# A change to a kernel

A Trainium2 kernel in raw Bass. Each change is traced through the code before it is run; then its result is given, and at the end why.

## The inputs

From the reference program:

~~~python
D_MODEL = 1024
BATCH = 1
SEQ = 2048
DEPTH = 1
CHUNK = 64
N_META = 16
HEAD_DIM = 64
A_HEADS = 8
A_KV_HEADS = 2
A_WINDOW = 128
A_WINDOW_CHUNKS = A_WINDOW // CHUNK
B_HEADS = 8
B_KV_RANK = 128
IDX_HEADS = 8
IDX_DIM = 64
TOPK_MAX = 256
B_Q_BLOCK = 64
D_FF = -(-8 * D_MODEL // (3 * 256)) * 256
DEEPNORM_ALPHA = (2 * DEPTH) ** 0.25
DEEPNORM_BETA = (8 * DEPTH) ** -0.25
A_Q = A_HEADS * HEAD_DIM
A_KV = A_KV_HEADS * HEAD_DIM
B_Q = B_HEADS * HEAD_DIM
IN_COLS = (A_Q, A_KV, A_KV, B_Q, B_KV_RANK, IDX_HEADS * IDX_DIM, IDX_DIM, IDX_HEADS, 2 * D_MODEL)
IN_WIDTH = sum(IN_COLS)
kernel_name = "hybrid_swa_sink_dsa_gated_deepnorm"
_drawn_inputs = setup_inputs
def setup_inputs(seed: int = 0) -> dict:
    key = jax.random.key(seed)
    ks = jax.random.split(key, 24)
    def nrm(k, shape, scale):
        return jax.random.normal(k, shape, jnp.float32) * scale
    beta = DEEPNORM_BETA
    return {
        "x": nrm(ks[0], (BATCH, SEQ, D_MODEL), 1.0),
        "meta_tokens": nrm(ks[1], (N_META, D_MODEL), 1.0),
        "ln0_g": 1.0 + nrm(ks[2], (D_MODEL,), 0.02),
        "ln0_b": nrm(ks[3], (D_MODEL,), 0.02),
        "w_in": nrm(ks[4], (DEPTH, D_MODEL, IN_WIDTH), D_MODEL ** -0.5),
        "b_gate": nrm(ks[5], (DEPTH, 2 * D_MODEL), 0.02),
        "kv_norm_g": 1.0 + nrm(ks[6], (DEPTH, B_KV_RANK), 0.02),
        "w_uk": nrm(ks[7], (DEPTH, B_HEADS, B_KV_RANK, HEAD_DIM), B_KV_RANK ** -0.5),
        "w_uv": nrm(ks[8], (DEPTH, B_HEADS, B_KV_RANK, HEAD_DIM), B_KV_RANK ** -0.5),
        "k_idx_g": 1.0 + nrm(ks[9], (DEPTH, IDX_DIM), 0.02),
        "k_idx_b": nrm(ks[10], (DEPTH, IDX_DIM), 0.02),
        "sinks": nrm(ks[11], (DEPTH, A_HEADS), 0.5),
        "w_o_a": nrm(ks[12], (DEPTH, A_Q, D_MODEL), A_Q ** -0.5 * beta),
        "w_o_b": nrm(ks[13], (DEPTH, B_Q, D_MODEL), B_Q ** -0.5 * beta),
        "w_out": nrm(ks[14], (DEPTH, D_MODEL, D_MODEL), D_MODEL ** -0.5 * beta),
        "ln1_g": 1.0 + nrm(ks[15], (DEPTH, D_MODEL), 0.02),
        "ln1_b": nrm(ks[16], (DEPTH, D_MODEL), 0.02),
        "w_ff_gate": nrm(ks[17], (DEPTH, D_MODEL, D_FF), D_MODEL ** -0.5),
        "w_ff_up": nrm(ks[18], (DEPTH, D_MODEL, D_FF), D_MODEL ** -0.5),
        "w_ff_down": nrm(ks[19], (DEPTH, D_FF, D_MODEL), D_FF ** -0.5 * beta),
        "ln2_g": 1.0 + nrm(ks[20], (DEPTH, D_MODEL), 0.02),
        "ln2_b": nrm(ks[21], (DEPTH, D_MODEL), 0.02),
    }
def setup_inputs(seed=0):
    import zlib
    import numpy as np
    out = dict(_drawn_inputs(seed))
    spreads = {}
    factors = {'meta_tokens': 8.0,
     'b_gate': 8.0,
     'kv_norm_g': 8.0,
     'k_idx_g': 5.134,
     'k_idx_b': 6.364,
     'sinks': 8.0,
     'ln1_g': 2.748,
     'ln1_b': 2.729,
     'ln2_g': 2.953,
     'ln2_b': 2.749}
    for name, (base, spread) in spreads.items():
        noise = np.random.default_rng([zlib.crc32(name.encode()), seed]).standard_normal(out[name].shape)
        drawn = base * np.exp(spread * noise) if base else spread * noise
        out[name] = __import__('jax').numpy.asarray(drawn.astype(out[name].dtype))
    for name, factor in factors.items():
        out[name] = (out[name] * factor).astype(out[name].dtype)
    return out
~~~

## The kernel

This version passes the check below. Parts that the changes do not touch are left out, as marked.

~~~python
from contextlib import ExitStack
import concourse.bass as bass
from concourse import mybir
ALU = mybir.AluOpType
ACT = mybir.ActivationFunctionType
AX = mybir.AxisListType.X
F32 = mybir.dt.float32
F32R = mybir.dt.float32r
I32 = mybir.dt.int32
BF16 = mybir.dt.bfloat16
P = 128
D = 1024
KT = D // P
SEQ = 2048
META = 16
L = SEQ + META
CHUNK = 64
HEADS = 8
DH = 64
# ... lines 20 to 22 left out
GROUP = 512
NG = SEQ // GROUP
TPG = GROUP // P
ALPHA = 2.0 ** 0.25
PAD = CHUNK
LP = L + PAD
BIG = 1e37
MARK = -3e38
R_QA, R_KA, R_VA, R_QB, R_CB, R_QI, R_KI, R_WI, R_GATE = 0, 512, 640, 768, 1280, 1408, 1920, 1984, 2048
SPLIT_CHUNKS = 16
GATE_COL = 1992
FIRST_CHUNKS, KEY_CHUNKS = [4, 5, 10, 15, 11, 12, 13, 14], 4
# ... lines 35 to 37 left out
MANTISSA = 23
EXPONENTS = [64, 32, 16, 8, 4, 2, 1]
ROUNDS = len(EXPONENTS) + 1 + MANTISSA
TILES = SEQ // P
STEPS = TILES * HEADS
WH = WA // 2
PT = 4
IDX_AHEAD = 4 * HEADS
LATE = TILES // 2 - 2
LATE_STEPS = {LATE: 37, LATE + 1: 71}
FIRST_STEP, LAST_STEP = -IDX_AHEAD - 7, max(HEADS * (2 * LATE - 2) + 10, STEPS - IDX_AHEAD + 1)
# ... lines 49 to 56 left out
class Scope(ExitStack):
# ... lines 58 to 64 left out
    def sem(self, name):
        self.all_sems.append(self.enter_context(self.nc.semaphore(f"{self.tag}_{name}")))
        return self.all_sems[-1]
# ... lines 68 to 73 left out
def make_identity(nc, pool, ident, ready):
    pool.memset(ident[:, :], 0.0)
    pool.drain()
    pool.affine_select(out=ident[:, :], in_=ident[:, :], compare_op=ALU.not_equal, fill=1.0, base=0,
                       pattern=[[-1, P]], channel_multiplier=1).then_inc(ready, 1)
def width(t):
    return META + P * (t + 1)
def blocks(t):
    many = -(-width(t) // 1024)
# ... lines 83 to 92 stand in the diff
        index = width(m // HEADS) + 200 if 0 <= m < STEPS else 0
        tally = 2 * width(2 * q + 2) + 3200 if 0 <= q < LATE - 1 else 0
# ... lines 95 to 101 stand in the diff
        m = n + IDX_AHEAD + 4
# ... lines 103 to 118 stand in the diff
def pieces_in(n):
    return [divmod(p, KT) for p in PIECE_STEPS.get(n, [])]
# ... lines 121 to 124 left out
def project_and_select(nc, x, meta_tokens, ln0_g, ln0_b, w_in, b_gate, kv_norm_g, k_idx_g, k_idx_b, h0, proj, v_nat, h_kept, c_kept, dist_kept, late_score, w_uk, wuk_t):
    c_nat_kept, c_hi_kept, c_lo_kept = c_kept
    with Scope(nc, "pj") as s:
        h_hi, h_lo = [s.sb(f"h_hi{u}", [P, KT, GROUP], F32R) for u in range(2)], [s.sb(f"h_lo{u}", [P, KT, GROUP], F32R) for u in range(2)]
        ident = s.sb("ident", [P, P])
        raw = [s.sb(f"raw{u}", [P, KT, P]) for u in range(2)]
        first_hi, first_lo = s.sb("first_hi", [P, KT, P], F32R), s.sb("first_lo", [P, KT, P], F32R)
        id_ready = s.sem("id_ready")
        first_loaded = s.sems("first_loaded")
        of_units = (s.sems("w_loaded"), s.sem("hi_ready"), s.sem("lo_ready"), s.sem("acc_ready"), s.sem("acc_copied"), s.sems("stored", 3), s.sems("h_loaded"),
                    s.sem("g_loaded"), s.sem("key_loaded"), s.sem("nat_ready"), s.sem("square_ready"), s.sem("var_ready"), s.sem("rstd_ready"),
                    s.sem("norm_ready"), s.sem("back_ready"), s.sem("key_hi"), s.sem("key_lo"), s.sem("v_stored"), s.sems("n_stored"), s.sems("c_stored"))
        of_search = (s.sem("iota_ready"), s.sem("scale_ready"), s.sem("wi_loaded"), s.sem("wi_ready"), s.sem("widx_ready"), s.sem("qi_loaded"), s.sem("qi_hi"), s.sem("qi_lo"),
                     s.sem("idx_ready"), s.sem("rel_ready"), s.sem("rel_free"), s.sem("idx_done"), s.sems("count_ready"), s.sems("sign_ready"),
                     s.sems("cand_ready"), s.sems("kth_ready"), s.sem("fix_ready"), s.sem("fix_counted"), s.sem("dist_ready"), s.sem("dist_stored"))
        def columns(chunk):
            first = chunk * P if chunk < SPLIT_CHUNKS else chunk * P - (R_GATE - GATE_COL)
            return w_in[0].rearrange("(k p) c -> p k c", p=P)[:, :, first:first + P]
        with Scope(nc, "ln") as a:
            xt = [a.sb(f"x{u}", [P, D]) for u in range(2)]
            spare = [late_score[1][:, c // 2, c % 2 * D:c % 2 * D + D] for c in range(4)] + [late_score[0][:, c, 0:D] for c in range(2)]
            raws = [t[:, :, :] for t in raw] + [t.rearrange("p (k c) -> p k c", k=KT) for t in spare]
            hm_hi, hm_lo = a.sb("hm_hi", [P, KT, META], F32R), a.sb("hm_lo", [P, KT, META], F32R)
            held_hi = [a.sb(f"held_hi{c}", [P, KT, P], F32R) for c in range(len(FIRST_CHUNKS))]
            held_lo = [a.sb(f"held_lo{c}", [P, KT, P], F32R) for c in range(len(FIRST_CHUNKS))]
            hb = [a.sb(f"h{v}", [P, D]) for v in range(3)]
            gain, shift = a.sb("gain", [P, D]), a.sb("shift", [P, D])
# ... lines 152 to 155 left out
            half_ln = a.sb("half", [P, 1])
            part = [late_score[0][:, c, D:D + GROUP] for c in range(2)] + [wuk_t[:, :, :].rearrange("p j c -> p (j c)")]
# ... lines 158 to 164 stand in the diff
            turned_ready, hi_ready, lo_ready = a.sem("turned_ready"), a.sem("hi_ready"), a.sem("lo_ready")
            held_hi_ready, held_lo_ready = a.sem("held_hi_ready"), a.sem("held_lo_ready")
            acc_ready, acc_copied = a.sem("acc_ready"), a.sem("acc_copied")
            part_stored, kept_stored = a.sems("part_stored", 3), a.sems("kept_stored")
# ... lines 169 to 183 stand in the diff
                return 0 if g == NG else META + g * GROUP
            with nc.Block() as block:
                @block.sync
                def _(sp):
# ... lines 188 to 191 left out
                        sp.dma_start(xt[i % 2][0:n, :], meta_tokens if r is None else x[0, r:r + P, :]).then_inc(x_loaded[i % 2], 16)
                    def store(i):
# ... lines 194 to 199 stand in the diff
                        sp.wait_ge(acc_copied, k + 1)
                        sp.dma_start(proj[row:row + P, col:col + width_of(g)], part[k % 3][:, 0:width_of(g)]).then_inc(part_stored[k % 3], 16)
                    def keep(g):
                        sp.wait_ge(lo_ready, ready_at(g))
# ... lines 204 to 212 stand in the diff
                        sp.dma_start(v_nat[0:PAD, half_cols * 64:half_cols * 64 + 64], zeros[0:PAD, 0:PAD]).then_inc(zero_stored, 16)
                    done = 0
# ... lines 215 to 231 stand in the diff
                            keep(1)
                    for k in range(done, len(SUMS)):
                        store_sum(k)
                    for g in range(2):
                        sp.wait_ge(kept_stored[g], 32)
                    for v in range(3):
                        sp.wait_ge(h_stored[v], 16 * len(range(v, NT, 3)))
                        sp.wait_ge(part_stored[v], 16 * len(range(v, len(SUMS), 3)))
                @block.gpsimd
                def _(pool):
                    make_identity(nc, pool, ident, id_ready)
                    pool.memset(half_ln[:, :], -0.5)
                    pool.memset(zeros[:, 0:PAD], 0.0).then_inc(zero_ready, 1)
# ... lines 245 to 249 left out
                    def add_shift(i):
                        n = TOKENS[i][1]
                        pool.wait_ge(scaled, i + 1)
                        pool.tensor_tensor(hb[i % 3][0:n, :], hb[i % 3][0:n, :], shift[0:n, :], ALU.add).then_inc(h_ready, 1)
                        pool.drain()
# ... lines 255 to 261 stand in the diff
                            pool.wait_ge(held_hi_ready, c + 1)
                            pool.tensor_tensor(held_lo[c][:, :, :], raws[c], f32(held_hi[c][:, :, :]), ALU.subtract).then_inc(held_lo_ready, 1)
                    add_shift(NT - 1)
                    pool.wait_ge(next_hi_ready, 1)
                    pool.tensor_tensor(first_lo[:, :, :], raw[0][:, :, :], f32(first_hi[:, :, :]), ALU.subtract).then_inc(next_lo_ready, 1)
                @block.vector
                def _(dve):
                    def statistics(i):
# ... lines 270 to 279 left out
                        if i >= 3:
# ... lines 281 to 287 stand in the diff
                        n = TOKENS[i][1]
                        dve.wait_ge(hi_ready, i + 1)
                        dve.tensor_tensor(split_of(h_lo, hm_lo, i), turned[i % 2][:, :, 0:n], f32(split_of(h_hi, hm_hi, i)), ALU.subtract).then_inc(lo_ready, 1)
                    for i in range(NT):
# ... lines 292 to 294 left out
                    low_part(NT - 2)
                    low_part(NT - 1)
                @block.tensor
                def _(pe):
# ... lines 299 to 318 left out
                    done = 0
# ... lines 320 to 327 left out
                def _(act):
                    def hold(c):
                        act.wait_ge(w_loaded[c], 16)
                        act.activation(held_hi[c][:, :, :], raws[c], ACT.Copy).then_inc(held_hi_ready, 1)
                    def scale(i):
                        n, u = TOKENS[i][1], i % 2
                        act.wait_ge(centered, i + 1)
                        act.wait_ge(rstd_ready, i + 1)
                        act.activation(hb[i % 3][0:n, :], hb[i % 3][0:n, :], ACT.Copy, scale=rstd[u][0:n, :]).then_inc(scaled, 1)
                    def high_part(i):
                        n, g = TOKENS[i][1], i // TPG
                        act.wait_ge(turned_ready, i + 1)
                        if g in (2, 3):
                            act.wait_ge(acc_ready, NF * (g - 1))
                            act.wait_ge(kept_stored[g - 2], 32)
                        act.activation(split_of(h_hi, hm_hi, i), turned[i % 2][:, :, 0:n], ACT.Copy).then_inc(hi_ready, 1)
                    def copy_sum(k):
                        n = width_of(SUMS[k][0])
                        act.wait_ge(acc_ready, k + 1)
                        if k >= 3:
                            act.wait_ge(part_stored[k % 3], 16 * (k // 3))
# ... lines 349 to 370 stand in the diff
            row = [a.sb(f"row{v}", [P, GROUP]) for v in range(3)]
            bias_rows = a.sb("bias_rows", [SPLIT_CHUNKS, P])
            ki_hi = a.sb("ki_hi", [P, L], F32R)
            kg, bias, stats, mean_var = a.sb("kg", [P, DH]), a.sb("bias", [P, SPLIT_CHUNKS]), a.sb("stats", [P, 6]), a.sb("mv", [P, 2])
            square, var_eps = a.sb("square", [P, 1]), a.sb("ve", [P, 2])
            ki_lo = a.sb("ki_lo", [P, L], F32R)
            kb, rstd, neg_scale, undo = a.sb("kb", [P, DH]), a.sb("rstd", [P, 2]), a.sb("neg_scale", [P, HEADS // 2]), a.sb("undo", [P, 2])
            count, wanted, sign = a.sb("count", [P, 2]), a.sb("wanted", [P, 2]), a.sb("sign", [P, 2])
            cg = a.sb("cg", [P, P])
            cin, kin, vin = a.sb("cin", [P, P]), a.sb("kin", [DH, P]), a.sb("vin", [P, P])
            cn, kn, vn = [a.sb(f"cn{u}", [P, P]) for u in range(2)], [a.sb(f"kn{u}", [P, 2, DH]) for u in range(2)], a.sb("vn", [P, P])
# ... lines 382 to 384 left out
            w_idx = a.sb("w_idx", [P, TILES, HEADS])
# ... lines 386 to 392 left out
            wi_all = dist[0:HEADS, 0:SEQ]
# ... lines 394 to 397 left out
            above, left = a.sb("above", [P, 2]), a.sb("left", [P, 2])
            powers, steps = a.sb("powers", [P, MANTISSA]), a.sb("steps", [P, 2, MANTISSA])
            eights = a.sb("eights", [P, 3, 8])
            half = a.sb("half", [P, 2])
            acc = [a.ps(f"acc{u}", [P, GROUP]) for u in range(2)]
            nat, back = a.ps("nat", [P, 512]), a.ps("back", [P, 512])
# ... lines 404 to 410 left out
            def cuts(t):
                many = 1 if width(t) < 400 else max(2, len(blocks(t)))
# ... lines 413 to 419 left out
            def search_a(n, half):
                q, at = divmod(n + HEADS, 2 * HEADS)
                return (q + 1, 2 * at - 1 + half) if 0 <= q < LATE - 1 else (None, None)
            def search_b(n, half):
                q, at = divmod(n, 2 * HEADS)
# ... lines 425 to 432 left out
            def measured(n):
                if n < HEADS:
                    return {-15: 0, -10: 1}.get(n)
                return n // HEADS + 1 if n % HEADS == 6 and n // HEADS + 1 < 2 * LATE else None
            def flat(tile):
                return tile[:, :, :].rearrange("p k c -> p (k c)")
# ... lines 439 to 445 stand in the diff
                    sp.dma_start(kg[:, :], k_idx_g.to_broadcast([P, DH])).then_inc(g_loaded, 16)
                    sp.dma_start(kb[:, :], k_idx_b.to_broadcast([P, DH])).then_inc(g_loaded, 16)
                    def load_keys(j):
# ... lines 449 to 451 left out
                        for dst, r, rows in ((cin, R_CB, P), (kin, R_KI, DH), (vin, R_VA, P)):
                            sp.dma_start(dst[0:rows, 0:n], proj[r:r + rows, first + PAD:first + PAD + n]).then_inc(key_loaded, 16)
                    def load_weights(k):
                        sp.wait_ge(lo_ready, k - 1)
                        sp.dma_start(raw[k % 2][:, :, :], columns(LOADS[k])).then_inc(w_loaded[k % 2], 16)
# ... lines 457 to 460 left out
                    def load_qi(t):
                        if t:
                            sp.wait_ge(qi_lo, t)
                        cols = slice(t * P + PAD + META, t * P + PAD + META + P)
# ... lines 465 to 470 stand in the diff
                        sp.wait_ge(acc_copied, u + 1)
                        sp.dma_start(proj[chunk * P:chunk * P + P, col:col + GROUP], row[u % 3][:, :]).then_inc(stored[u % 3], 16)
# ... lines 473 to 477 left out
                    def store_natural(j):
                        first, n = KEY_TILES[j]
                        sp.wait_ge(square_ready, j + 1)
                        sp.dma_start(v_nat[first + PAD:first + PAD + n, :], vn[0:n, :]).then_inc(v_stored, 16)
# ... lines 482 to 490 left out
                    for n in range(FIRST_STEP, LAST_STEP + 1):
                        m = n + IDX_AHEAD
                        for u in units_in(n):
# ... lines 494 to 503 stand in the diff
                                store_keys(u - 3)
                            for r in range(2):
# ... lines 506 to 511 stand in the diff
                                sp.sem_clear(sem)
                        if measured(n - 1) is not None:
                            store_distances(measured(n - 1))
                    store_row(len(UNITS) - 1)
                    for v in range(3):
                        sp.wait_ge(stored[v], 16 * len(range(v, len(UNITS), 3)))
# ... lines 518 to 523 left out
                def _(pool):
                    pool.iota(ints, pattern=[[-1, L]], base=META, channel_multiplier=1).then_inc(iota_ready, 1)
# ... lines 526 to 546 left out
                    def low_index(t):
                        pool.drain()
                        pool.wait_ge(qi_hi, t + 1)
                        pool.tensor_tensor(qi_2[t % 2][DH:P, :, :], qi[DH:P, :, :], f32(qi_2[t % 2][DH:P, :, :]), ALU.subtract).then_inc(qi_lo, 1)
# ... lines 551 to 610 left out
                    def settle_first(q):
# ... lines 612 to 614 left out
                        pool.tensor_tensor(fix_cand[:, :], one(kth, 1), steps[:, 1, MANTISSA - 1:MANTISSA], ALU.subtract).then_inc(fix_ready, 1)
# ... lines 616 to 662 left out
                def _(pe):
                    def turn_keys(j):
                        n = KEY_TILES[j][1]
                        if j == 0:
                            pe.wait_ge(widx_ready, 1)
# ... lines 668 to 672 left out
                        pe.transpose(nat[0:n, 0:P], cin[:, 0:n], ident[:, :])
                        pe.transpose(nat[0:n, 2 * P:2 * P + DH], kin[:, 0:n], ident[0:DH, 0:DH])
                        pe.transpose(nat[0:n, P:2 * P], vin[:, 0:n], ident[:, :]).then_inc(nat_ready, 1)
                    def turn_back(j):
                        n = KEY_TILES[j][1]
# ... lines 678 to 683 stand in the diff
                        chunk, g, k = UNITS[u]
                        if c == 0:
# ... lines 686 to 698 left out
                    def index(m, b):
                        t, h = divmod(m, HEADS)
                        i = idx_at[m, b]
                        a0, wb = cuts(t)[b]
                        if h == 0 and b == 0:
                            pe.wait_ge(qi_lo, t + 1)
                            pe.wait_ge(key_lo, t + 2)
                        if i >= 2:
                            pe.wait_ge(rel_ready, i - 1)
                        for a in range(0, wb, 512):
                            n = min(512, wb - a)
                            cols = slice(a0 + a, a0 + a + n)
# ... lines 711 to 721 stand in the diff
                        m = n + IDX_AHEAD + 2
                        pieces = pieces_in(n)
                        for b in range(index_blocks(m))[:1]:
                            index(m, b)
# ... lines 726 to 729 left out
                        for b in range(index_blocks(m))[1:]:
                            index(m, b)
# ... lines 732 to 734 left out
                def _(act):
                    def high_part(k):
                        if k == 1:
                            act.wait_ge(first_loaded[1], 16)
                        else:
                            act.wait_ge(w_loaded[k % 2], 16 * (k // 2))
                            act.wait_ge(acc_ready, LAST_OF_LOAD[k - 2] + 1)
                        act.activation(w_hi[k % 2][:, :, :], raw[k % 2][:, :, :], ACT.Copy).then_inc(hi_ready, 1)
                    def evacuate(u):
                        chunk, g, k = UNITS[u]
                        act.wait_ge(acc_ready, u + 1)
                        if u >= 3:
                            act.wait_ge(stored[u % 3], 16 * (u // 3))
                        if chunk < SPLIT_CHUNKS:
                            act.activation(row[u % 3][:, :], acc[u % 2][:, :], ACT.Copy).then_inc(acc_copied, 1)
                        else:
                            at = chunk - SPLIT_CHUNKS
                            act.activation(row[u % 3][:, :], acc[u % 2][:, :], ACT.Sigmoid, bias=bias[:, at:at + 1]).then_inc(acc_copied, 1)
                    def squares(j):
# ... lines 754 to 760 left out
                        act.activation(vn[0:n, :], nat[0:n, P:2 * P], ACT.Copy).then_inc(square_ready, 1)
                    def high_keys(j):
                        first, n = KEY_TILES[j]
# ... lines 764 to 769 stand in the diff
                        act.wait_ge(qi_loaded, 32 * (t + 1))
                        act.activation(qi_2[t % 2][:, :, :], qi[:, :, :], ACT.Copy).then_inc(qi_hi, 1)
# ... lines 772 to 789 left out
                    def tally(q, r):
# ... lines 791 to 793 left out
                        else:
# ... lines 795 to 797 left out
                            act.activation(one(cand, 1), verdict[:, :], ACT.Identity, scale=steps[:, 1, i:i + 1], bias=one(cand, 1))
                            act.drain()
                        act.activation(junk_s[:, 0:width(t)], score_of(t), ACT.Sign, bias=one(cand, 1), accum_out=one(count, 1)).then_inc(count_ready[1], 1)
                    def part_b(n, half):
# ... lines 802 to 804 left out
                        elif q:
                            if r == 0:
                                flip(q)
# ... lines 808 to 814 stand in the diff
                    for j in range(HEADS // 2):
                        act.activation(wuk_t[:, j, :], nat[:, j * P:j * P + P], ACT.Copy, scale=neg_scale[:, j:j + 1])
                    act.drain()
                    act.sem_inc(widx_ready, 1)
                    high_index(0)
                    for n in range(FIRST_STEP, LAST_STEP + 1):
# ... lines 821 to 843 left out
                def _(dve):
# ... lines 845 to 868 left out
                    def low_keys(j):
# ... lines 870 to 872 left out
                        dve.tensor_tensor(ki_lo[:, first:first + n], back[:, P:P + n], f32(ki_hi[:, first:first + n]), ALU.subtract).then_inc(key_lo, 1)
                    def sum_index(m, b):
# ... lines 875 to 879 left out
                        if h == 0:
                            dve.tensor_scalar(out, rel[i % RELS][:, 0:wb], w_idx[:, t, h:h + 1], None, ALU.mult).then_inc(rel_free, 1)
# ... lines 882 to 927 left out
                    def tally(q, r):
# ... lines 929 to 1041 left out
                    dve.wait_ge(widx_ready, 1)
                    dve.wait_ge(g_loaded, 48)
                    for n in range(FIRST_STEP, LAST_STEP + 1):
# ... lines 1045 to 1054 left out
                        t, at = selected(n)
                        if t:
                            select(t, at, 0)
# ... lines 1058 to 1062 left out
                        if index_blocks(m) and m % HEADS == HEADS - 1:
                            hide(m // HEADS)
# ... lines 1065 to 1070 stand in the diff
    return s.all_sems
def attention(nc, proj, v_nat, wuk_t, w_uv, sinks, attn, c_kept, dist_kept, score, done_with):
    c_nat_kept, c_hi_kept, c_lo_kept = c_kept
    with Scope(nc, "at") as s:
        ident = s.sb("ident", [P, P])
        c_nat = s.sb("c_nat", [P, 17 * P])
        wuv = s.sb("wuv", [P, HEADS, DH])
# ... lines 1078 to 1107 left out
        above, left = s.sb("above", [P, 2]), s.sb("left", [P, 2])
        powers, steps = s.sb("powers", [P, MANTISSA]), s.sb("steps", [P, 2, MANTISSA])
# ... lines 1110 to 1113 left out
        id_ready, const_ready, w_loaded, c_loaded = s.sem("id_ready"), s.sem("const_ready"), s.sem("w_loaded"), s.sems("c_loaded")
# ... lines 1115 to 1180 left out
        with nc.Block() as block:
            @block.sync
            def _(sp):
# ... lines 1184 to 1247 left out
            def _(pool):
# ... lines 1249 to 1389 left out
            def _(pe):
# ... lines 1391 to 1414 left out
                def window_logits(t, n):
# ... lines 1416 to 1418 left out
                    for h in range(4 * n, 4 * n + 4):
                        r = slice(h % 2 * DH, h % 2 * DH + DH)
                        at = h % 2 * 512 + h // 2 % 2 * 256
                        last = pe.matmul(big_l[i % 2][:, at:at + WA], qa[r, h // 2, :], k_win[r, n, :], start=True, stop=True)
                    last.then_inc(log_ready, 1)
                def transpose(item):
                    u, k = turn_at[item]
                    kind, n, f = item
                    if kind == "window":
                        pe.wait_ge(exp_a, 4 * n + f + 1)
                    elif f == 0:
                        pe.wait_ge(p_ready, n + 1)
                    if k:
                        pe.wait_ge(turn_free[u], k)
                    if kind == "window":
                        for m in range(4):
                            h, b = 2 * f + m // 2, m % 2
                            last = pe.transpose(turn[u][0:WH, m * P:m * P + P], u_a[:, h, b * WH:b * WH + WH], ident[:, :])
                    else:
                        for m, (a, rows) in enumerate(fours(n // HEADS)[f]):
                            last = pe.transpose(turn[u][0:rows, m * P:m * P + P], u_b[n % 3][:, a:a + rows], ident[:, :])
                    last.then_inc(turn_ready[u], 1)
                def weigh(item):
                    u, k = turn_at[item]
                    v, _ = pt_at[item]
# ... lines 1444 to 1531 left out
            def _(act):
# ... lines 1533 to 1535 left out
                def latent_exp(n):
# ... lines 1537 to 1539 left out
                    act.activation(u_b[n % 3][:, 0:width(t)], u_b[n % 3][:, 0:width(t)], ACT.Exp, bias=min_b[:, c, len(blocks(t)) - 1:len(blocks(t))],
                                   scale=-1.0, accum_out=den_b[:, c:c + 1]).then_inc(p_ready, 1)
# ... lines 1542 to 1549 left out
                def evacuate(item):
# ... lines 1551 to 1554 left out
                    rows, many = four[0][1], len(four)
# ... lines 1556 to 1586 left out
                def tally(q, r):
# ... lines 1588 to 1640 left out
            def _(dve):
# ... lines 1642 to 1751 left out
                def tally(q, r):
# ... lines 1753 to 1815 left out
def mix_and_ffn(nc, proj, attn, h0, h1_turned_d, h1_nat, comb, f_kept, down_comb, w_o_a, w_o_b, w_out, ln1_g, ln1_b, w_gate, w_up, w_down,
                ln2_g, ln2_b, out, outer):
    with Scope(nc, "ff") as s:
        ident = s.sb("ident", [P, P])
# ... lines 1820 to 1836 left out
        raw_all = s.sb("raw", [P, 3 * KT * 2 * P])
        stats, mean_var = s.sb("stats", [P, TPG, 2, 6]), s.sb("mv", [P, TPG, 2])
        half_stats = s.sb("half_stats", [P, TPG, 2, 6])
        var_eps, rstd, half = s.sb("ve", [P, TPG]), s.sb("rstd", [P, TPG]), s.sb("half", [P, 1])
# ... lines 1841 to 1851 left out
        raw = [raw_all[:, 4 * D + u * D:4 * D + u * D + D] for u in range(2)]
# ... lines 1853 to 1862 left out
        w_loaded, hi_ready, lo_ready, w_used = s.sems("w_loaded"), s.sems("hi_ready"), s.sems("lo_ready"), s.sems("w_used")
# ... lines 1864 to 1909 left out
        after = NI * (NQ - 1)
        NORMS = {after + k: (0, 0, a) for a, k in enumerate((1, 4, 8, 12))} | {after + k: (0, 1, a) for a, k in enumerate((16, 20, 24, 28))}
# ... lines 1912 to 1949 left out
        with nc.Block() as block:
            @block.sync
            def _(sp):
# ... lines 1953 to 2031 left out
                def store_sum(it, j):
                    sp.wait_ge(fsum_ready, 4 * it + j + 1)
                    p, k = divmod(it, NI)
                    sp.dma_start(f_kept[p, DOWN.index(FSUMS[j])][:, k, :], fsums[:, j, :]).then_inc(fsum_stored[j], 16)
# ... lines 2036 to 2155 left out
            def _(pool):
# ... lines 2157 to 2225 left out
                for d in range(D_STEPS):
# ... lines 2227 to 2229 left out
                    if d - 1 in NORMS:
                        at, h, a = NORMS[d - 1]
# ... lines 2232 to 2243 left out
            def _(act):
# ... lines 2245 to 2378 left out
                def scale(p, h, a):
                    act.wait_ge(centered2, norm_index(p, h, a) + 1)
                    act.wait_ge(rstd_ready, TPG * (NG + 2 * p + h) + a + 1)
                    act.activation(resid[h][:, a, :], resid[h][:, a, :], ACT.Copy, scale=rstd[:, a:a + 1]).then_inc(scaled2, 1)
# ... lines 2383 to 2476 left out
            def _(dve):
# ... lines 2478 to 2562 left out
                def corner(it, which, m):
                    q, at = {"11": (1, 0), "22": (3, 0), "12": (6, 1)}[which]
# ... lines 2565 to 2717 left out
            def _(pe):
# ... lines 2719 to 2795 left out
                def down(d):
# ... lines 2797 to 2808 left out
                    for a in range(TPG):
                        if k == 0 and before >= 0:
                            pe.wait_ge(added, TPG * before + a + 1)
                        at = slice(a * P, a * P + P)
# ... lines 2813 to 2830 left out
def build(nc, x, meta_tokens, ln0_g, ln0_b, w_in, b_gate, kv_norm_g, w_uk, w_uv, k_idx_g, k_idx_b, sinks, w_o_a, w_o_b,
          w_out, ln1_g, ln1_b, w_ff_gate, w_ff_up, w_ff_down, ln2_g, ln2_b, out, phases=4):
    h0 = nc.dram_tensor("h0", (L, D), F32, kind="Internal").ap()
    proj = nc.dram_tensor("proj", (4096, LP), F32, kind="Internal").ap()
# ... lines 2835 to 2837 left out
    c_kept = (nc.dram_tensor("c_nat_kept", (L, P), F32, kind="Internal").ap(), nc.dram_tensor("c_hi_kept", (P, L), F32, kind="Internal").ap(),
              nc.dram_tensor("c_lo_kept", (P, L), F32, kind="Internal").ap())
    dist_kept = nc.dram_tensor("dist_kept", (TILES, P, L), F32, kind="Internal").ap()
    with Scope(nc, "out") as outer:
        outer.sems("stored", TPG + 1)
# ... lines 2843 to 2873 left out
~~~

## The check

Each version is built for the chip and then run in the instruction-level simulator with its race detector on. The run must end, and the outputs must be finite and agree with the reference within bounds. A version can fail by a data race, a semaphore race, a deadlock, NaN or inf, wrong values, a read of memory that it has not written, or a refusal by the build. The simulator fills memory that was never written with NaN and refuses most reads of bytes that still belong to an earlier tile.

## Change 1, to the kernel above

~~~diff
--- before.py
+++ after.py
@@ -83,10 +83,13 @@
     size = -(-width(t) // many // META) * META
     return [(a, min(size, width(t) - a)) for a in range(0, width(t), size)]
 def unit_order():
-    many = len(OTHERS)
-    units = [(c, g, k) for k, c in enumerate(OTHERS[:many - 2]) for g in (2, 3)]
-    units += [(OTHERS[k], g, k) for g in (2, 3) for k in (many - 2, many - 1)]
-    return units + [(c, g, len(OTHERS) + k) for k, c in enumerate(OTHERS) for g in (0, 1)], 2 * OTHERS
+    many, left = len(OTHERS), len(LEFT)
+    units = [(c, 3, k) for k, c in enumerate(LEFT[:KEY_CHUNKS])]
+    units += [(c, g, KEY_CHUNKS + k) for k, c in enumerate(LEFT[KEY_CHUNKS:]) for g in (2, 3)]
+    units += [(c, g, left + k) for k, c in enumerate(OTHERS[:many - 2]) for g in (2, 3)]
+    units += [(OTHERS[k], g, left + k) for g in (2, 3) for k in (many - 2, many - 1)]
+    half = len(units)
+    return units + [(c, g, left + many + k) for k, c in enumerate(OTHERS) for g in (0, 1)], LEFT + 2 * OTHERS, half
 def piece_steps():
     def columns(n):
         m, (t, h), q = n + IDX_AHEAD, divmod(n, HEADS), (n + HEADS) // (2 * HEADS)
@@ -95,7 +98,7 @@
         chosen = [1, 2, 1, 2, 1, 1, 1, 0][h] * width(t + 1) if 0 < t < 2 * LATE - 1 else 0
         return 500 + 1.2 * index + tally + chosen
     steps, lead, passed, total = {}, KT * (-FIRST_STEP - IDX_AHEAD), 0, sum(columns(n) for n in range(-IDX_AHEAD, LAST_STEP + 1))
-    done, many_in_all, held_at = 0, KT * len(UNITS), LAST_STEP
+    done, many_in_all, first_half, held_at = 0, KT * len(UNITS), KT * FIRST_HALF, LAST_STEP
     for n in range(FIRST_STEP, LAST_STEP + 1):
         passed += columns(n) if n >= -IDX_AHEAD else 0
         due = KT * (n - FIRST_STEP + 1) if n < -IDX_AHEAD else lead + (many_in_all - lead) * passed / total + KT * (n > LAST_STEP - HEADS)
@@ -103,16 +106,18 @@
         if m >= 0 and m % HEADS == 0 and m < STEPS:
             due = max(due, KT * (m // HEADS + 4))
         many = max(0, min(int(due + 0.01), many_in_all) - done)
-        if done < many_in_all // 2:
-            many = min(many, many_in_all // 2 - done)
-            held_at = n if done + many == many_in_all // 2 else held_at
+        if done < first_half:
+            many = min(many, first_half - done)
+            held_at = n if done + many == first_half else held_at
         elif n <= held_at + RELOAD_STEPS:
             many = 0
-        steps[n] = range(done, done + min(many, KT if done < many_in_all // 2 or n > LAST_STEP - HEADS else KT - 1))
+        steps[n] = range(done, done + min(many, KT if done < first_half or n > LAST_STEP - HEADS else KT - 1))
         done = steps[n].stop
     return steps
 OTHERS = [0, 1, 2, 3, 6, 7, 8, 9] + list(range(SPLIT_CHUNKS, 2 * SPLIT_CHUNKS))
-UNITS, LOADS = unit_order()
+LEFT = [10, 5, 15, 4, 11, 12, 13, 14]
+UNITS, LOADS, FIRST_HALF = unit_order()
+LEFT_UNITS, LATE_WI, EARLY = KEY_CHUNKS + 2 * (len(LEFT) - KEY_CHUNKS), 5, 3 * GROUP
 LAST_OF_LOAD = {k: max(u for u, x in enumerate(UNITS) if x[2] == k) for k in range(len(LOADS))}
 LAST_OF_GROUP = {g: max(u for u, x in enumerate(UNITS) if x[1] == g) for g in range(NG)}
 PIECE_STEPS = piece_steps()
@@ -158,7 +163,8 @@
             zeros = part[0]
             turned = [a.ps(f"turned{u}", [P, KT, P]) for u in range(2)]
             acc = [a.ps(f"acc{v}", [P, GROUP]) for v in range(4)]
-            gb_loaded, zero_ready, zero_stored = a.sem("gb_loaded"), a.sem("zero_ready"), a.sem("zero_stored")
+            gain_loaded, shift_loaded = a.sem("gain_loaded"), a.sem("shift_loaded")
+            zero_ready, zero_stored = a.sem("zero_ready"), a.sem("zero_stored")
             x_loaded, w_loaded = a.sems("x_loaded"), a.sems("w_loaded", len(FIRST_CHUNKS))
             var_ready, rstd_ready, centered, scaled, h_ready = a.sem("var_ready"), a.sem("rstd_ready"), a.sem("centered"), a.sem("scaled"), a.sem("h_ready")
             h_stored = a.sems("h_stored", 3)
@@ -169,15 +175,22 @@
             next_hi_ready, next_lo_ready = of_units[1], of_units[2]
             TOKENS = [(META + P * i, P, P * i) for i in range(TILES)] + [(0, META, None)]
             NT, NF = len(TOKENS), len(FIRST_CHUNKS)
-            SUMS = [(g, c) for g in range(NG) for c in range(NF)] + [(NG, c) for c in range(KEY_CHUNKS)]
+            SUMS = [(g, c) for g in range(2) for c in range(NF)] + [(2, c) for c in range(KEY_CHUNKS)] + [(NG, c) for c in range(KEY_CHUNKS)]
+            BEHIND = {3: [0], 4: [1], 5: [2], 6: [3], 7: [4], 8: [5], 9: [6, 7, 8], 10: [9], 11: [10], 12: [11],
+                      13: [12, 13, 14, 15, 16], 14: [17], 15: [18], 16: [19, 20, 21, 22, 23]}
+            HELD = {4: [0], 5: [1], 6: [2], 7: [3], 8: [4], 9: [5], 10: [6, 7]}
+            COPIED_AHEAD = {12: [11, 12, 13]}
+            COPIED_BEHIND = BEHIND | {12: [], 13: [14, 15, 16]}
             def ready_at(g):
                 return min(TPG * (g + 1), NT)
             def split_of(tiles, meta, i):
                 return tiles[i // TPG % 2][:, :, i % TPG * P:i % TPG * P + P] if i < TILES else meta[:, :, :]
             def sums_behind(i):
-                return [2 * (i - TPG), 2 * (i - TPG) + 1] if TPG <= i < TILES else []
+                return BEHIND.get(i, [])
             def held_in(i):
-                return [2 * (i - 3), 2 * (i - 3) + 1] if 3 <= i < 3 + NF // 2 else []
+                return HELD.get(i, [])
+            def held_ahead(i):
+                return [c for n in ((9, 10) if i == 2 * TPG else (i + 1,)) for c in held_in(n)] if i <= 2 * TPG else []
             def width_of(g):
                 return META if g == NG else GROUP
             def first_column(g):
@@ -194,6 +207,8 @@
                         col, n, r = TOKENS[i]
                         sp.wait_ge(h_ready, i + 1)
                         sp.dma_start(h0[col:col + n, :], hb[i % 3][0:n, :]).then_inc(h_stored[i % 3], 16)
+                    def load_held(c):
+                        sp.dma_start(raws[c], columns(FIRST_CHUNKS[c])).then_inc(w_loaded[c], 16)
                     def store_sum(k):
                         g, c = SUMS[k]
                         row, col = FIRST_CHUNKS[c] * P, PAD + first_column(g)
@@ -204,9 +219,10 @@
                         sp.dma_start(h_kept[g, 0], f32(h_hi[g][:, :, :]).rearrange("p k c -> p (k c)")).then_inc(kept_stored[g], 16)
                         sp.dma_start(h_kept[g, 1], f32(h_lo[g][:, :, :]).rearrange("p k c -> p (k c)")).then_inc(kept_stored[g], 16)
                     load(0)
-                    sp.dma_start(gain[:, :], ln0_g.rearrange("(a d) -> a d", a=1).to_broadcast([P, D])).then_inc(gb_loaded, 16)
+                    sp.dma_start(gain[:, :], ln0_g.rearrange("(a d) -> a d", a=1).to_broadcast([P, D])).then_inc(gain_loaded, 16)
                     load(1)
-                    sp.dma_start(shift[:, :], ln0_b.rearrange("(a d) -> a d", a=1).to_broadcast([P, D])).then_inc(gb_loaded, 16)
+                    sp.dma_start(shift[:, :], ln0_b.rearrange("(a d) -> a d", a=1).to_broadcast([P, D])).then_inc(shift_loaded, 16)
+                    load_held(0)
                     sp.wait_ge(zero_ready, 1)
                     sp.dma_start(proj[R_KA:R_KA + P, 0:PAD], zeros[:, 0:PAD]).then_inc(zero_stored, 16)
                     for half_cols in range(2):
@@ -215,17 +231,16 @@
                     for i in range(NT):
                         if i + 2 < NT:
                             load(i + 2)
-                        for c in held_in(i + 2):
-                            sp.dma_start(raws[c], columns(FIRST_CHUNKS[c])).then_inc(w_loaded[c], 16)
-                        if i == 7:
+                        if 0 < i < NF:
+                            load_held(i)
+                        if i == 8:
                             for u in range(2):
                                 sp.wait_ge(held_lo_ready, u + 1)
                                 sp.dma_start(raw[u][:, :, :], columns(LOADS[u])).then_inc(first_loaded[u], 16)
                         store(i)
-                        if i >= 2:
-                            for _ in sums_behind(i - 2):
-                                store_sum(done)
-                                done += 1
+                        for _ in COPIED_AHEAD.get(i - 1, []) + COPIED_BEHIND.get(i - 1, []):
+                            store_sum(done)
+                            done += 1
                         if i == 6:
                             keep(0)
                         if i == 10:
@@ -255,7 +270,7 @@
                     for i in range(NT):
                         inverse_root(i)
                         if i == 1:
-                            pool.wait_ge(gb_loaded, 32)
+                            pool.wait_ge(shift_loaded, 16)
                         if i:
                             add_shift(i - 1)
                         for c in held_in(i):
@@ -281,7 +296,7 @@
                             dve.wait_ge(turned_ready, i - 2)
                             dve.wait_ge(h_stored[v], 16 * (i // 3))
                         if i == 0:
-                            dve.wait_ge(gb_loaded, 32)
+                            dve.wait_ge(gain_loaded, 16)
                         dve.scalar_tensor_tensor(out=hb[v][0:n, :], in0=xt[u][0:n, :], scalar=mean_var[u][0:n, 0:1], in1=gain[0:n, :],
                                                  op0=ALU.subtract, op1=ALU.mult).then_inc(centered, 1)
                     def low_part(i):
@@ -349,22 +364,20 @@
                         else:
                             act.wait_ge(zero_stored, 48)
                         act.activation(part[k % 3][:, 0:n], acc[k % 4][:, 0:n], ACT.Copy).then_inc(acc_copied, 1)
-                    done = 0
+                    scale(0)
                     for i in range(NT):
-                        scale(i)
-                        for c in held_in(i):
+                        if i + 1 < NT:
+                            scale(i + 1)
+                        for c in held_ahead(i):
                             hold(c)
-                        if i:
-                            high_part(i - 1)
-                        if i >= 2:
-                            for _ in sums_behind(i - 2):
-                                copy_sum(done)
-                                done += 1
-                    high_part(NT - 1)
-                    act.wait_ge(first_loaded[0], 16)
-                    act.activation(first_hi[:, :, :], raw[0][:, :, :], ACT.Copy).then_inc(next_hi_ready, 1)
-                    for k in range(done, len(SUMS)):
-                        copy_sum(k)
+                        for k in COPIED_AHEAD.get(i, []):
+                            copy_sum(k)
+                        high_part(i)
+                        if i + 1 == NT:
+                            act.wait_ge(first_loaded[0], 16)
+                            act.activation(first_hi[:, :, :], raw[0][:, :, :], ACT.Copy).then_inc(next_hi_ready, 1)
+                        for k in COPIED_BEHIND.get(i, []):
+                            copy_sum(k)
             done_with = a.all_sems
         with Scope(nc, "se") as a:
             w_hi, w_lo = [first_hi, a.sb("w_hi", [P, KT, P], F32R)], [first_lo, a.sb("w_lo", [P, KT, P], F32R)]
@@ -439,7 +452,7 @@
             with nc.Block() as block:
                 @block.sync
                 def _(sp):
-                    sp.dma_start(wi_all, proj[R_WI:R_WI + HEADS, PAD + META:LP]).then_inc(wi_loaded, 16)
+                    sp.dma_start(wi_all[:, 0:EARLY], proj[R_WI:R_WI + HEADS, PAD + META:PAD + META + EARLY]).then_inc(wi_loaded, 16)
                     sp.dma_start(wuk.rearrange("r (h d) -> r h d", h=HEADS), w_uk[0].rearrange("h r d -> r h d")).then_inc(wi_loaded, 16)
                     sp.dma_start(bias_rows[:, :], b_gate[0].rearrange("(c p) -> c p", p=P)).then_inc(wi_loaded, 16)
                     sp.dma_start(cg[:, :], kv_norm_g.to_broadcast([P, P])).then_inc(g_loaded, 16)
@@ -465,6 +478,12 @@
                         for half in range(2):
                             sp.dma_start(qi[half * DH:half * DH + DH, :, :],
                                          proj[R_QI:R_QI + 512, cols].rearrange("(h d) c -> d h c", d=DH)).then_inc(qi_loaded, 16)
+                    def left_stored():
+                        for v in range(3):
+                            sp.wait_ge(stored[v], 16 * len(range(v, LEFT_UNITS, 3)))
+                    def load_late_wi():
+                        sp.wait_ge(stored[UNITS.index((15, 3, 2)) % 3], 16)
+                        sp.dma_start(wi_all[:, EARLY:SEQ], proj[R_WI:R_WI + HEADS, PAD + META + EARLY:LP]).then_inc(wi_loaded, 16)
                     def store_row(u):
                         chunk, g, k = UNITS[u]
                         col = PAD + META + g * GROUP
@@ -494,10 +513,15 @@
                             chunk, g, k = UNITS[u]
                             if u == LAST_OF_LOAD[k] and k + 3 < len(LOADS):
                                 load_weights(k + 3)
+                            if u + 1 == 12:
+                                for v in range(3):
+                                    sp.wait_ge(stored[v], 16)
                             if u + 1 < NK:
                                 load_keys(u + 1)
                             if u:
                                 store_row(u - 1)
+                            if u == LATE_WI - 1:
+                                load_late_wi()
                             if u < NK:
                                 store_natural(u)
                             if 3 <= u < NK + 3:
@@ -506,6 +530,8 @@
                                 if u == LAST_OF_GROUP[r + 2]:
                                     load_group(r)
                         if m >= 0 and m % HEADS == 5 and m // HEADS + 2 < TILES:
+                            if m // HEADS + 2 == 2 * TPG:
+                                left_stored()
                             load_qi(m // HEADS + 2)
                         if n == STEPS // 2:
                             for sem in done_with:
@@ -678,6 +704,8 @@
                         pe.wait_ge(norm_ready, j + 1)
                         if j:
                             pe.wait_ge(key_lo, j)
+                        if j == LATE_WI - 2:
+                            turn_late_wi()
                         pe.transpose(back[:, 0:n], cn[j % 2][0:n, :], ident[0:n, 0:n])
                         pe.transpose(back[:, P:P + n], kn[j % 2][0:n, :, :].rearrange("p a d -> p (a d)"), ident[0:n, 0:n]).then_inc(back_ready, 1)
                     def piece(u, c):
@@ -711,11 +739,16 @@
                             pe.matmul(big_i[i % 2][:, a:a + n], qi_2[t % 2][:, h, :], ki_hi[:, cols], start=True, stop=False)
                             last = pe.matmul(big_i[i % 2][:, a:a + n], qi_2[t % 2][:, h, :], ki_lo[:, cols], start=False, stop=True)
                         last.then_inc(idx_ready, 1)
+                    def turn_late_wi():
+                        pe.wait_ge(wi_loaded, 64)
+                        for t in range(EARLY // P, TILES):
+                            at = 2 * P + (t - EARLY // P) * HEADS
+                            pe.transpose(back[:, at:at + HEADS], wi_all[:, t * P:t * P + P], ident[0:HEADS, 0:HEADS])
                     def turn_constants():
                         pe.wait_ge(wi_loaded, 48)
                         for j in range(HEADS // 2):
                             pe.transpose(nat[:, j * P:j * P + P], wuk[:, j * P:j * P + P], ident[:, :])
-                        for t in range(TILES):
+                        for t in range(EARLY // P):
                             pe.transpose(back[:, t * HEADS:t * HEADS + HEADS], wi_all[:, t * P:t * P + P], ident[0:HEADS, 0:HEADS])
                         pe.transpose(back[:, P:P + SPLIT_CHUNKS], bias_rows[:, :], ident[0:SPLIT_CHUNKS, 0:SPLIT_CHUNKS]).then_inc(wi_ready, 1)
                     for n in range(FIRST_STEP, LAST_STEP + 1):
@@ -764,6 +797,10 @@
                         act.wait_ge(back_ready, j + 1)
                         if j >= 2:
                             act.wait_ge(c_stored[j % 2], 32 * (j // 2))
+                        if j == LATE_WI - 2:
+                            many = TILES - EARLY // P
+                            act.activation(w_idx[:, EARLY // P:TILES, :], back[:, 2 * P:2 * P + many * HEADS].rearrange("p (t h) -> p t h", h=HEADS), ACT.Copy,
+                                           scale=HEADS ** -0.5 * DH ** -0.5).then_inc(widx_ready, 1)
                         act.activation(ch[j % 2][:, 0:n], back[:, 0:n], ACT.Copy)
                         act.activation(ki_hi[:, first:first + n], back[:, P:P + n], ACT.Copy).then_inc(key_hi, 1)
                     def high_index(t):
@@ -808,7 +845,7 @@
                             tally(q, r)
                     high_part(1)
                     act.wait_ge(wi_ready, 1)
-                    act.activation(w_idx[:, :, :], back[:, 0:TILES * HEADS].rearrange("p (t h) -> p t h", h=HEADS), ACT.Copy,
+                    act.activation(w_idx[:, 0:EARLY // P, :], back[:, 0:EARLY // P * HEADS].rearrange("p (t h) -> p t h", h=HEADS), ACT.Copy,
                                    scale=HEADS ** -0.5 * DH ** -0.5)
                     act.activation(bias[:, :], back[:, P:P + SPLIT_CHUNKS], ACT.Copy)
                     act.wait_ge(scale_ready, 1)
@@ -1065,6 +1102,7 @@
                         if t:
                             select(t, at, 1)
                         if n == -15:
+                            dve.wait_ge(widx_ready, 2)
                             first_pair()
                         if measured(n) is not None and n < 0:
                             distances(measured(n))
~~~

### Trace

**Step 1. The hunks.**
- `unit_order`, `piece_steps`: LEFT units come first, `half` is returned, and `first_half` replaces `many_in_all // 2`.
- Constants: LEFT, FIRST_HALF, LEFT_UNITS, LATE_WI, EARLY.
- ln scope: `gb_loaded` splits in two; SUMS shrinks; BEHIND, HELD and COPIED tables; SP loads and stores re-timed; Act loop re-ordered.
- se scope: `wi_all` loads in two parts (wi_loaded to 64); waits on `stored` precede `load_keys(12)`, the late load and `load_qi(8)`.
- `turn_late_wi` writes `back` 256..287; Act fills `w_idx[:, 12:16]` and increments `widx_ready`; DVE waits for 2 at n = -15.

**Step 2. Unit counts.** OTHERS has 8 + 16 = 24 chunks and LEFT has 8. First half: 4 + 8 + 44 + 4 = 60 units. Second: 48. Total: 108, where it was 96. LOADS has 8 + 48 = 56 entries, and the largest k is 32 + 23 = 55. LEFT_UNITS = 12. `UNITS.index((15, 3, 2))` is 2. The indices agree.

**Step 3. SUMS in the ln block.** There are 16 + 4 + 4 = 24 sums, and BEHIND lists 0..23 once each. Could `high_part(8)` starve? It waits for acc_ready 8, and sums 6 and 7 sit at PE i = 9. They need held chunks 6 and 7. Act holds 5, 6 and 7 at i = 8, before `high_part(8)`, through `held_ahead`, and Pool lowers 6 and 7 at i = 10. `add_shift(9)` needs scale(9), which Act also issues first at i = 8. Accumulators 2 and 3 were freed by copies 2 and 3. No cycle shows in the printed lines; the DVE loop body is left out.

**Step 4. `high_part(12)`.** It waits for acc_ready 16. Sum 15 uses acc[3], so it needs copy 11, which `COPIED_AHEAD = {12: [11, 12, 13]}` places ahead of it. Copy 13 needs store 10, which SP issues at i = 12. Copies 14, 15 and 16 need stores 11 to 13, issued at SP i = 13. The tail from 19 is drained by `range(done, len(SUMS))`. Closed.

**Step 5. Late w_idx.** SP at u = 4 waits for `stored[2]` 16, which is chunk 15's group 3 row, then loads columns 1536..2047. PE waits `wi_loaded, 64` before the transposes, after `key_lo` j. Columns 256..287 stay within the 2 KiB of `back`. Act reads them after `back_ready`, whose increment sits on a later transpose; the Trainium skill states that matmuls complete in program order. `dve.wait_ge(widx_ready, 2)` stands before `distances(0)`. No race shows. Where turn_back(3) falls on PE is left out.

**Step 6. Keys and queries of late groups.** Before `load_keys(12)`, units 0 to 2 (chunks 10, 5, 15) must be stored, one on each semaphore. `left_stored` waits for 64 on each of three, which is 12 rows. Act's wait on `stored[u % 3]` before refilling a row keeps these counts in order. Closed.

**Step 7. Does `piece_steps` still place every piece?** many_in_all = 8 × 108 = 864; first_half = 480. LATE = 6, FIRST_STEP = -39, LAST_STEP = max(90, 97) = 97, lead = 56.

Sum of `columns` over -32..97:
- constant: 130 × 500 = 65,000
- index: 1.2 × 8 × (16 × 344 + 128 × 120) = 200,294
- tally (n = -8..71): 16 × (5 × 4000 + 512 × 10) = 401,920
- chosen (t = 1..10): 9 × (2720 + 7040) = 87,840

Total: 755,054.

Through n = 23: 28,000 + 48,922 + 136,192 + 8,352 = 221,466. So due = 56 + 808 × 221,466 / 755,054 = 293.0, and done is at most 293.

**Step 8. The first half against its cap.** Each step takes `min(many, KT ...)`, at most 8. From n = 24 the cost is at least 5024 + 1488 + 500 = 7012, usually 7668 or more, which is about 8.2 to 8.9 pieces due, so the cap binds. Whatever the demand, done after n = 46 is at most 293 + 23 × 8 = 477. The 480th piece falls at n = 47 at the earliest, and `held_at` is reassigned to at least 47, since each pass with done below 480 and enough demand sets it again.

**Step 9. The second half.** RELOAD_STEPS is in a left-out line; call it R, at least 0. Pieces resume at n = 48 + R. The cap is `KT - 1` = 7 up to n = 89 and 8 for n = 90..97.
- 48 + R to 89: (42 - R) × 7 = 294 - 7R
- 90 to 97: 64

At most 358 - 7R are placed, while 384 remain. Even with R = 0, 26 pieces are missing: done ends at no more than 838.

**Step 10. Is the model right for the version before?** There the half is 384, with 712 beyond the lead. At n = 39, passed is 36,000 + 73,958 + 216,576 + 21,312 = 347,846, and due is 384.0, so held_at = 39. The second half has (50 - R) × 7 + 64 = 414 - 7R places for 384, enough for R up to 4. The old schedule fits with little slack; holding eight steps later removes 56 places, more than the whole surplus of 30. The arithmetic is consistent.

**Step 11. What the missing pieces do.** `pieces_in` reads only PIECE_STEPS, and no printed line tops it up. 838 pieces are 104 whole units and six pieces. SP then runs `store_row(len(UNITS) - 1)`, that is `sp.wait_ge(acc_copied, 107 + 1)`. `acc_copied` rises once per evacuated unit, and an evacuation needs `acc_ready` u + 1 from a finished unit, so it stops near 104. The wait is never met. SP does not leave the block.

**Step 12. Weighing.** Steps 3 to 6 show no race and no unwritten read in the printed lines. The piece shortage does not depend on timing: it is fixed at build by integers. The run is expected to stop at the end of project_and_select, with SP waiting for acc_copied 108. Unless a left-out line checks the schedule at build, the forecast is a hang.

Verdict before the run: it deadlocks (chance of passing: 4 in 100).

### Result

The version deadlocked.

~~~text
DeadlockException: Deadlock detected!
simulate(): machine quiescent with 5 timeline(s) still parked — deadlock:
  Core 0: SP is stuck at I-2179 (DMACopy, kernel.py:491): pj_acc_copied (Sem113) is 103 and must be >= 108. Everything found on this core that adds to it has run; ACT I-9640 (Activation, kernel.py:785) is the last in program order.
  Core 0: DVE is stuck at I-11871 (EventSemaphore, just before kernel.py:1700): barrier_Pool_Activation_PE_DVE_SP_release (Sem97) is 0 and must be >= 1. PL I-11876 (EventSemaphore, just before kernel.py:75) would add 4, but comes 1 instruction after I-11875, where PL is stuck; 2 more instructions would add to it.
  Core 0: PL is stuck at I-11875 (EventSemaphore, just before kernel.py:75): barrier_Pool_Activation_PE_DVE_SP_gather (Sem96) is 3 and must be >= 4. SP I-11872 (Drain, just before kernel.py:1223) would add 1, but comes 6 instructions after I-2179, where SP is stuck; 8 more instructions would add to it.
  Core 0: PE is stuck at I-11869 (EventSemaphore, just before kernel.py:1436): barrier_Pool_Activation_PE_DVE_SP_release (Sem97) is 0 and must be >= 1. PL I-11876 (EventSemaphore, just before kernel.py:75) would add 4, but comes 1 instruction after I-11875, where PL is stuck; 2 more instructions would add to it.
  Core 0: ACT is stuck at I-11867 (EventSemaphore, just before kernel.py:1573): barrier_Pool_Activation_PE_DVE_SP_release (Sem97) is 0 and must be >= 1. PL I-11876 (EventSemaphore, just before kernel.py:75) would add 4, but comes 1 instruction after I-11875, where PL is stuck; 2 more instructions would add to it.
~~~

## Trying a fix

Steps 8 to 11 found this: SP waits in `store_row(107)` for `pj_acc_copied` 108, and ACT's increments end at 103. `PIECE_STEPS` must place all 864 pieces. Lifting the second half's `KT - 1` cap to `KT` does so without moving the first half.

~~~diff
--- before.py
+++ after.py
@@ -112,5 +112,5 @@
         elif n <= held_at + RELOAD_STEPS:
             many = 0
-        steps[n] = range(done, done + min(many, KT if done < first_half or n > LAST_STEP - HEADS else KT - 1))
+        steps[n] = range(done, done + min(many, KT))
         done = steps[n].stop
     return steps
~~~

With `held_at` 47, the old cap places 838 - 7R pieces; 103 copied units make R likely 1 or 2. The new cap leaves room for 400 - 8R, at least the 384 needed; `due` stays ahead of it until the pieces run out. At R = 2 nothing is spare: the last piece falls at n = 97. Eight pieces a step already occur in the first half and the tail. A wrong value that the hang hid is the remaining risk. Chance of passing: 86 in 100.

The patched version passed the check.

The run confirms that every piece now finds a step; the patched version was not run on a chip. The patch cures the fault and keeps the change. It gives up the free place per step that `KT - 1` kept in the second half through n = 89. At R = 2, which leans on the left-out RELOAD_STEPS, all 384 places are used. Raising `due` before n = 24, so that the first half ends sooner, would be another place to mend.

## Why change 1 failed

The rule is the code's: a wait needs its increments, and `store_row(len(UNITS) - 1)` counts all units while `piece_steps` ends at LAST_STEP whether or not pieces remain. The old kernel had the same cap, but its half of 384 ended at n = 39, leaving 414 places less 7 per reload step. A chip would hang too, since the missing work is absent from the program (not run).

The trace in hindsight. The forecast was right, by the real cause. Steps 7 to 9 decided it, and the figures that the bound uses recount.

Step 8 is false in "about 8.2 to 8.9": at n = 33 the cost is 500 + 1641.6 + 5024 + 1568 = 8733.6, so 9.3 pieces. The bound does not use it.

RELOAD_STEPS was left out, and the bound rightly took any value from 0. Steps 3 and 5 lean on left-out PE and DVE lines; the patched version's pass settles them for the simulator only. No second fault showed.

To carry over. When a change adds units to a statically paced schedule or moves its midpoint, sum the per-step caps over the steps that remain and compare that with the pieces left, because a later wait counts every unit.
